# A change to a kernel

A Trainium2 kernel in raw Bass. Each change is traced through the code before it is run; then its result is given, and at the end why.

## The inputs

From the reference program:

~~~python
D_MODEL = 1024
BATCH = 1
SEQ = 256
DEPTH = 4
DEC_BATCH = 8
DEC_SEQ = 16
PAST_LEN = 128
CHUNK = 64
N_META = 16
N_MIXERS = 3
N_A = (DEPTH + N_MIXERS - 1) // N_MIXERS
N_B = (DEPTH + N_MIXERS - 2) // N_MIXERS
N_C = DEPTH // N_MIXERS
N_HEADS = 16
N_KV_HEADS = 4
HEAD_DIM = D_MODEL // N_HEADS
GROUP = N_HEADS // N_KV_HEADS
IDX_HEADS = 8
IDX_DIM = 64
TOP_K_MAX = 256
Q_BLOCK = 128
NEG_INF = -1e30
N_BUCKETS = 32
MAX_DISTANCE = 128
D_RNN = D_MODEL
LRU_BLOCKS = 4
LRU_BLOCK = D_RNN // LRU_BLOCKS
CONV_B = 4
LRU_C = 8.0
CONV_C = 3
D_FF = -(-8 * D_MODEL // (3 * 256)) * 256
RMS_EPS = 1e-6
kernel_name = "hybrid_dsa_rglru_shortconv_stream_step"
~~~

The reference program's inputs, by name, type and shape:

~~~text
x_prompt: float32 [1, 256, 1024]
x_sample: float32 [8, 16, 1024]
cache_k: float32 [2, 8, 128, 4, 64]
cache_v: float32 [2, 8, 128, 4, 64]
cache_kidx: float32 [2, 8, 128, 64]
state_h: float32 [1, 8, 1024]
state_conv_b: float32 [1, 8, 3, 1024]
state_conv_c: float32 [1, 8, 2, 1024]
meta_tokens: float32 [16, 1024]
rel_bias: float32 [32, 16]
norm_mix: float32 [4, 1024]
norm_ffn: float32 [4, 1024]
norm_final: float32 [1024]
a_wq: float32 [2, 1024, 1024]
a_wk: float32 [2, 1024, 256]
a_wv: float32 [2, 1024, 256]
a_wo: float32 [2, 1024, 1024]
a_wiq: float32 [2, 1024, 512]
a_wik: float32 [2, 1024, 64]
a_wiw: float32 [2, 1024, 8]
b_wy: float32 [1, 1024, 1024]
b_by: float32 [1, 1024]
b_wx: float32 [1, 1024, 1024]
b_bx: float32 [1, 1024]
b_conv_w: float32 [1, 4, 1024]
b_conv_b: float32 [1, 1024]
b_wr: float32 [1, 4, 256, 256]
b_br: float32 [1, 1024]
b_wi: float32 [1, 4, 256, 256]
b_bi: float32 [1, 1024]
b_lam: float32 [1, 1024]
b_wo: float32 [1, 1024, 1024]
b_bo: float32 [1, 1024]
c_win: float32 [1, 1024, 3072]
c_conv_w: float32 [1, 3, 1024]
c_wo: float32 [1, 1024, 1024]
f_wg: float32 [4, 1024, 2816]
f_wu: float32 [4, 1024, 2816]
f_wd: float32 [4, 2816, 1024]
~~~

## The kernel

This version passes the check below. Parts that the changes do not touch are left out, as marked.

~~~python
from contextlib import ExitStack
import numpy as np
import concourse.bass as bass
from concourse import mybir
F32 = mybir.dt.float32
F32R = mybir.dt.float32r
BF16 = mybir.dt.bfloat16
ALU = mybir.AluOpType
ACT = mybir.ActivationFunctionType
D = 1024
CH = D // 128
META, SEQ = 16, 256
NP_TOK = META + SEQ
NB, NQ, PAST = 8, 16, 128
T = NP_TOK + NB * NQ
S0 = NP_TOK
DEPTH, FF = 4, 2816
FCH = FF // 128
HEADS, KVH, HD = 16, 4, 64
# ... lines 20 to 22 left out
KEYS_S = PAST + NQ
KEYS_A = META + 2 * CHUNK
KEYS_B = NP_TOK
TOPK_P, TOPK_S = 64, 36
ROUNDS_P = TOPK_P // 8
PAD_S = -TOPK_S % 8
ROUNDS_S = (TOPK_S + PAD_S) // 8
REL = NP_TOK - 1
RELW = REL + 128
TAKEN, INADM, DUMMY = -2.0 ** 127, -2.0 ** 126, 2.0 ** 126
MASKED = -1e30
RING = 4
AHEAD = 3
U_ATTN, U_REC, U_CONV, U_FFN = 25, 28, 32, 44 + 24
MIX = [U_ATTN, U_REC, U_CONV, U_ATTN]
UNIT0 = [sum(MIX[:l]) + l * U_FFN for l in range(DEPTH)]
NU = UNIT0[3] + MIX[3] + U_FFN
T_ATTN, T_REC, T_CONV, T_FFN = 25, 8 + 8 + 8, 24 + 8, 44 + 8
MIXT = [T_ATTN, T_REC, T_CONV, T_ATTN]
# ... lines 42 to 76 left out
def program(nc, w_all, x_t, params, consts, rel_t, st_b, st_h, st_c, ck_t, cki_t, cv,
            y_t, k_t, v_t, ki_t, h_o, cb_o, cc_o):
    ctx = ExitStack()
    with ctx:
# ... lines 81 to 99 left out
        def sem(name):
            return ctx.enter_context(nc.semaphore(name))
# ... lines 102 to 111 left out
        sq, sqsum, std, rstd = (sb(n, [128, T]) for n in ("sq", "sqsum", "std", "rstd"))
# ... lines 113 to 129 left out
        ident = cst[:, C_ID:C_ID + 128]
        R = Region(rh, hbytes)
        q_t = R.sb("q_t", [128, CH, SEQ])
        q_s = R.sb("q_s", [128, 2, NB + 1, 4, NQ])
        k_p = R.sb("k_p", [128, 2, NP_TOK])
        k_s = R.sb("k_s", [128, NB, 2, KEYS_S])
        v_tok = R.sb("v_tok", [128, 4, 256])
# ... lines 137 to 142 left out
        work = [R.sb("work_a", [128, KEYS_A]), R.sb("work_b", [128, KEYS_B]), R.sb("work_s", [128, KEYS_S + PAD_S])]
        mask = [R.sb("mask_a", [128, KEYS_A], BF16), R.sb("mask_b", [128, KEYS_B], BF16),
# ... lines 145 to 147 left out
        R = Region(rb, buf_bytes)
        v_f = R.sb("v_f", [128, 2, T])
# ... lines 150 to 158 left out
        R = Region(ra, buf_bytes)
        pt = [R.sb(f"pt{s}", [128, 3, 512]) for s in range(2)]
        v_n = R.sb("v_n", [16, NB, 256])
        R = Region(rtemp, 4 * T * 4)
        NL = 5
# ... lines 164 to 167 left out
        R = Region(rh, hbytes)
# ... lines 169 to 177 left out
        R = Region(rh, hbytes)
# ... lines 179 to 183 left out
        bank = [ctx.enter_context(nc.psum_tensor(f"bank{n}", [128, 512], F32)) for n in range(8)]
# ... lines 185 to 188 left out
        unit_used = sem("unit_used")
        evacuated = sem("evacuated")
# ... lines 191 to 211 left out
        aux_ready = sem("aux_ready")
        sc_done = sem("sc_done")
        relu_done = sem("relu_done")
        summed = sem("summed")
        wsum_done = sem("wsum_done")
        masks = sem("masks")
        vt_done, vt_ready = sem("vt_done"), sem("vt_ready")
# ... lines 219 to 257 left out
        def o_group(a, j):
            kind = quads[use[a][j]][0][0]
            if kind == "prompt" and j % 2 == 0:
                return None
            return (j // 2 if kind == "prompt" else 4 + j - 8)
# ... lines 263 to 300 left out
        def _(sp):
            def load(i, u, k):
# ... lines 303 to 305 left out
                src = w_all[u] if i is None else w_all[bass.ds(i * k + u, 1)].rearrange("o p n -> (o p) n")
                sp.dma_start(raw[:, s, :], src).then_inc(raw_in[s], 16)
# ... lines 308 to 317 left out
            for m in range(0, CH, 2):
                sp.wait_ge(y_ready, m + 2)
                sp.dma_start(y_t[:, m:m + 2, :], x[:, m:m + 2, META:T]).then_inc(y_out, 16)
            sp.wait_ge(y_out, 16 * CH // 2)
        @block.gpsimd
        def _(pool):
# ... lines 324 to 326 left out
            def load_core(a):
                pool.dma_start(bias_p[:], bass.AP(scratch.tensor, offset=REL - (META + 128),
                                                  ap=[[RELW - 1, 128], [128 * RELW, HEADS], [1, NP_TOK]])).then_inc(in_bias, 16)
                for pr in range(2):
                    pool.dma_start(bias_s[:, pr, :], bass.AP(scratch.tensor, offset=8 * pr * 128 * RELW + REL - PAST,
                                   ap=[[128 * RELW, 8], [RELW - 1, NQ], [1, KEYS_S]])).then_inc(in_bias, 16)
                    pool.dma_start(bias_m[:, pr, :], bass.AP(scratch.tensor, offset=8 * pr * 128 * RELW + REL,
                                   ap=[[128 * RELW, 8], [RELW - 1, NQ], [1, META]])).then_inc(in_bias, 16)
# ... lines 335 to 340 left out
            def squares(n, m, tile):
                if tile is not None:
                    pool.wait_ge(evacuated, tile + 1)
# ... lines 344 to 352 left out
            def histories(rows, first, step_, width, n):
                v = rows[:, :, first - width:first]
                return bass.AP(v.tensor, offset=v.offset, ap=[list(v.ap[0]), list(v.ap[1]), [step_, n], [1, width]])
            def recurrent(l):
                pool.wait_ge(unit_used, UNIT0[l])
# ... lines 358 to 371 left out
                def restart(m):
                    pool.wait_ge(decays, 2 * m + 2)
                    first = a_r[:, m, S0:T].rearrange("p (b q) -> p b q", b=NB)[:, :, 0]
# ... lines 375 to 389 left out
                for what in (restart, scale, merge):
                    for m in range(0 if what is merge else 4, CH):
# ... lines 392 to 408 left out
            for l in range(DEPTH):
                if l in LAYER_OF_A:
                    a = LAYER_OF_A.index(l)
                    if a:
                        pool.wait_ge(unit_used, UNIT0[l])
                        pool.memset(w_blk[:], 0.0).then_inc(pool_set, 1)
                        load_keys(a)
                        load_core(a)
                    pool.wait_ge(aux_ready, 3 * a + 1)
                    pool.dma_start(ki_t[a], kiw[0:64, :]).then_inc(out_sem, 16)
                    pool.wait_ge(evacuated, TILE0[l] + 9)
                    pool.dma_start(k_t[a][:, :, 0:NP_TOK], k_p[:]).then_inc(out_sem, 16)
                    for pr in range(2):
                        pool.dma_start(k_t[a][:, pr, NP_TOK:T].rearrange("p (b q) -> p b q", b=NB),
# ... lines 423 to 428 stand in the diff
                    recurrent(l)
                if l == 2:
                    pool.wait_ge(conv_ready, 3 * CH)
                    pool.tensor_copy(hist_c[:], histories(ce, CC_P, CC_S, 2, 1 + NB)).then_inc(hist, 1)
                    pool.wait_ge(hist, 2)
                    pool.dma_start(cc_o, hist_c[:]).then_inc(out_sem, 16)
                for m in range(CH):
# ... lines 436 to 441 left out
        def _(pe):
            def unit(i, u, k, blocks, rhs, c0, ps, first, last, fed_from=None, cols=128, off=0, done=True):
                s = u % RING
                pe.wait_ge(lo_ready, aff(i, k, u + 1))
                hi, lo = rhs
                out = ps[0:cols, 0:T - c0]
                for n, (b, kc) in enumerate(blocks):
                    if fed_from is not None:
                        pe.wait_ge(fed, fed_from + kc + 1)
                    wh, wl = (w[:, s, b * 128:b * 128 + cols] for w in (w_hi, w_lo))
                    pe.matmul(out, wh, hi[:, kc, c0:T], start=(first and n == 0), stop=False)
                    pe.matmul(out, wh, lo[:, kc, c0:T], start=False, stop=False)
                    mm = pe.matmul(out, wl, hi[:, kc, c0:T], start=False, stop=(last and n == len(blocks) - 1))
                if done:
                    mm.then_inc(unit_used, 1)
            def bank_free(i, k, tile):
                if tile >= 4:
                    pe.wait_ge(evacuated, aff(i, k, tile - 3))
            full = [(b, b) for b in range(8)]
            def sum_squares(n):
# ... lines 462 to 464 left out
                pe.matmul(bank[4][:, 0:T], ones[:], sqsum[:], start=True, stop=True).then_inc(ss_done, 1)
            def project(l, u0, t0, n4, rhs, c0, fed_from, norm=None):
                if norm is not None:
                    for j in range(4):
                        bank_free(None, 0, t0 + j)
                        unit(None, u0 + j, 0, full, rhs, c0, bank[(t0 + j) % 4], True, True, fed_from if j == 0 else None)
# ... lines 471 to 473 left out
                with pe.Fori(0, n4) as i:
                    for j in range(4):
                        bank_free(i, 4, t0 + j)
                        unit(i, u0 + j, 4, full, rhs, c0, bank[(t0 + j) % 4], True, True,
                             fed_from if j == 0 else None)
            def ffn(l):
                u0, t0 = UNIT0[l] + MIX[l], TILE0[l] + MIXT[l]
                project(l, u0, t0, 44 // 4, (a_hi, a_lo), C0[l], FED[l]["ffn"], 2 * l + 1)
                u0, t0 = u0 + 44, t0 + 44
                with pe.Fori(0, 2) as i:
                    for j in range(4):
                        bank_free(i, 4, t0 + j)
                        for w in range(3):
                            blocks = [(b, 8 * w + b) for b in range(8) if 8 * w + b < FCH]
                            unit(i, u0 + 3 * j + w, 12, blocks, (h_hi, h_lo), C0[l], bank[(t0 + j) % 4],
                                 w == 0, w == 2, FED[l]["hid"] if j == 0 else None)
            def attention(l, a):
                u0, t0 = UNIT0[l], TILE0[l]
# ... lines 492 to 508 stand in the diff
                    pe.wait_ge(in_small, 64)
                pe.matmul(bank[4][:, 0:T], cst[0:64, C_DUP:C_DUP + 128], kiw[0:64, :], start=True, stop=True)
                for n, c in enumerate((META, META + 128, S0)):
                    mm = pe.transpose(bank[5][:, 8 * n:8 * n + 8], kiw[64:72, c:c + 128], cst[64:72, C_ID + 64:C_ID + 72])
                mm.then_inc(aux_done, 1)
                proj(3)
                pe.wait_ge(aux_ready, 3 * a + 2)
                pe.matmul(bank[5][:, 64:72], w_exp[:], cst[:, C_BSEL:C_BSEL + 8], start=True, stop=True).then_inc(aux_done, 1)
                proj(4)
                pe.wait_ge(aux_ready, 3 * a + 3)
# ... lines 519 to 522 left out
                pe.wait_ge(evacuated, t0 + 5)
                def score_bank(r):
                    r += 24 * a
                    if r >= 2:
                        pe.wait_ge(relu_done, r - 1)
                    return bank[6 + r % 2]
                def stream_sum(b):
                    pe.wait_ge(relu_done, 24 * a + 6 * (b // 2) + 4 + b % 2 + 1)
                    pe.matmul(bank[4][:, 0:KEYS_S], w_blk[:, b, :], relu_s[b % 2][:], start=(b == 0),
                              stop=(b == NB - 1)).then_inc(wsum_done, 1)
                for k in range(4):
                    proj(5 + k)
                    for n in range(4):
                        h, t = (4 * k + n) % 8, (4 * k + n) // 8
                        ps, base, keys = score_bank(6 * k + n), 64 * (h % 2), (KEYS_A, KEYS_B)[t]
                        c = META + 128 * t
                        pe.matmul(ps[:, 0:keys], qi_t[base:base + 64, h // 2, c - META:c - META + 128], ki_p[base:base + 64, 0:keys],
                                  start=True, stop=True).then_inc(sc_done, 1)
                    for n in range(2):
                        b = 2 * k + n
                        ps = score_bank(6 * k + 4 + n)
                        for par_ in range(2):
                            base = 64 * par_
                            mm = pe.matmul(ps[base:base + 64, 0:KEYS_S],
                                           qi_s[base:base + 64, b].rearrange("p h q -> p (h q)"),
                                           ki_s[base:base + 64, b, :], start=True, stop=True)
                        mm.then_inc(sc_done, 1)
                        if k:
# ... lines 551 to 570 stand in the diff
                quad_of = [j for j, q in enumerate(use[a]) for _ in quads[q]]
                def stream_q(gp, b, base):
                    return q_s[base:base + 64, gp, b].rearrange("p r q -> p (r q)")
                def logits(n):
                    kind, gp, what = items[n]
                    N = IB[a] + n
                    if n >= 2:
                        pe.wait_ge(lg_ready, N - 1)
                    ps = lbank[n % 2]
                    if kind == "prompt":
                        t, gi, r = what
                        keys, base, c = (KEYS_A, KEYS_B)[t], 64 * gi, META + 128 * t
                        pe.matmul(ps[:, 0:keys], ident_b[:], mask[t][:, 0:keys], start=True, stop=False)
                        mm = pe.matmul(ps[:, 0:keys], q_t[base:base + 64, 4 * gp + r, c - META:c - META + 128],
                                       k_p[base:base + 64, gp, 0:keys], start=False, stop=True)
                    elif kind == "sample":
                        b = what
                        pe.matmul(ps[:, 0:KEYS_S], sel_b[:, b, :], mask[2][:, 0:KEYS_S], start=True, stop=True)
                        for gi in range(2):
                            base = 64 * gi
                            mm = pe.matmul(ps[base:base + 64, 0:KEYS_S], stream_q(gp, b, base),
                                           k_s[base:base + 64, b, gp, :], start=False, stop=True, skip_group_check=True)
                    else:
                        for gi in range(2):
                            base = 64 * gi
                            mm = pe.matmul(ps[base:base + 64, 0:META], stream_q(gp, NB, base),
                                           k_p[base:base + 64, gp, 0:META], start=True, stop=True)
                    mm.then_inc(lg_done, 1)
                def turn(n):
# ... lines 600 to 602 left out
                    if n == 0:
                        pe.wait_ge(vt_ready, 2 * (a + 1))
# ... lines 605 to 611 left out
                    for c, keys, i in kt_of(use[a][j]):
                        ps, col = (small_bank(j), 128 * r) if i == 2 else (bank[2 + r // 2], 256 * i + 128 * (r % 2))
                        mm = pe.transpose(ps[0:keys, col:col + 128], lg[n % NL][:, c:c + keys], ident)
                    mm.then_inc(tr_done, 1)
                def values(j):
# ... lines 617 to 625 left out
                    ps = bank[5 + og % 2]
                    if kind == "prompt":
                        _, gp, (t, gi, _) = quads[use[a][j]][0]
                        base, g = 64 * gi, 2 * gp + gi
                        for i, (_, keys, tile) in enumerate(kts):
                            mm = pe.matmul(ps[base:base + 64, :], v_tok[0:keys, (0, 1, 3)[tile], 64 * g:64 * g + 64],
                                           p[0:keys, tile, :], start=(i == 0), stop=(i == len(kts) - 1))
                    else:
                        if kind == "sample" and og in (4,):
                            pe.wait_ge(in_vnew, 16 * NB * (a + 1))
                        for n, (_, gp, b) in enumerate(quads[use[a][j]]):
                            for gi in range(2):
                                base, g = 64 * gi, 2 * gp + gi
                                cols = slice(128 * n + base, 128 * n + base + 64)
                                out = ps[base:base + 64, 64 * n:64 * n + 64]
                                if kind == "sample":
                                    pe.matmul(out, v_c[:, b, 64 * g:64 * g + 64], p[:, 0, cols], start=True, stop=False)
                                    mm = pe.matmul(out, v_n[:, b, 64 * g:64 * g + 64], p[0:NQ, 2, cols], start=False, stop=True)
                                else:
                                    mm = pe.matmul(out, v_tok[0:META, 3, 64 * g:64 * g + 64], p[0:META, 2, cols], start=True, stop=True)
                    mm.then_inc(pv_done, 1)
# ... lines 647 to 691 left out
        def _(act):
# ... lines 693 to 700 left out
            def split(i, k, u):
                if i is None and u >= NU:
                    return
                s = u % RING
                if u >= RING:
                    act.wait_ge(unit_used, aff(i, k, u - RING + 1))
                act.wait_ge(raw_in[s], aff(i, 4 * k, 16 * (u // RING + 1)))
                nc.scalar.activation(w_hi[:, s, :], raw[:, s, :], ACT.Copy).then_inc(hi_ready, 1)
            def normed(n, m, tile, dst, g):
                if tile is not None:
                    act.wait_ge(evacuated, tile + 1)
                nc.scalar.activation(dst[:, m, :], x[:, m, :], ACT.Copy, scale=par[:, g, m:m + 1]).then_inc(xhi, 1)
# ... lines 713 to 716 left out
            def rms(n):
# ... lines 718 to 721 left out
                nc.scalar.activation(std[:], bank[4][:, 0:T], ACT.Sqrt, bias=eps_c[:], scale=1.0 / D).then_inc(std_ready, 1)
# ... lines 723 to 728 left out
            def ffn(l):
                u0, t0, c0 = UNIT0[l] + MIX[l], TILE0[l] + MIXT[l], C0[l]
# ... lines 731 to 733 left out
                with act.Fori(0, FCH // 2) as i:
                    for j in range(2):
                        split(i, 4, u0 + 2 * j + AHEAD)
                        split(i, 4, u0 + 2 * j + 1 + AHEAD)
                        act.wait_ge(evacuated, aff(i, 4, t0 + 2 * j + 1))
                        nc.scalar.activation(silu_s[:, c0:T], gate_s[:, c0:T], ACT.Silu).then_inc(silu_ready, 1)
                        act.wait_ge(hid_ready, aff(i, 2, FCH * l + j + 1))
                        dst = h_hi[:, bass.ds(i * 2 + j, 1), c0:T].rearrange("p o t -> p (o t)")
                        nc.scalar.activation(dst, hid_s[:, c0:T], ACT.Copy).then_inc(hid_hi, 1)
# ... lines 743 to 745 left out
            def attention(l, a):
# ... lines 747 to 751 left out
                for k in range(4):
                    split(None, 0, u0 + 5 + k + AHEAD)
                    for n in range(6):
                        r = 24 * a + 6 * k + n
                        act.wait_ge(sc_done, r + 1)
                        if n < 4:
# ... lines 758 to 761 left out
                            dst = relu_p[s % 2][:, 0:keys]
                        else:
                            b = 8 * a + 2 * k + n - 4
                            if b >= 2:
                                act.wait_ge(wsum_done, b - 1)
                            keys = KEYS_S
                            dst = relu_s[b % 2][:]
                        nc.scalar.activation(dst, bank[6 + r % 2][:, 0:keys], ACT.Relu).then_inc(relu_done, 1)
# ... lines 770 to 776 left out
                for n in range(len(items) + 8):
                    if n < len(items):
                        kind, gp, what = items[n]
                        keys = (KEYS_A, KEYS_B)[what[0]] if kind == "prompt" else KEYS_S if kind == "sample" else META
# ... lines 781 to 785 left out
                    for j, e in enumerate(ends):
                        q = use[a][j]
                        if int(e) + 2 == n:
# ... lines 789 to 792 left out
                            if w:
                                nc.scalar.activation(pt[j % 2][:, 0:w, 256:512],
                                                     bank[3][:, 0:256 * w].rearrange("p (t c) -> p t c", t=w), ACT.Copy).then_inc(pt_act, 1)
                            cols = slice(0, 128 * len(quads[q]))
                            nc.scalar.activation(pt[j % 2][0:META, 2, cols], small_bank(j)[0:META, cols], ACT.Copy).then_inc(pt_act, 1)
                        if int(e) + 5 == n and o_group(a, j) is not None:
                            og = o_group(a, j)
# ... lines 800 to 802 left out
                            src, dst = out_views(a, j, b_hi)
                            nc.scalar.activation(dst, src, ACT.Copy).then_inc(o_hi, 1)
                residual(l, [(u0 + 17 + m, u0 + 18 + m) for m in range(CH)], t0 + 17, a_hi, P_NFFN + l)
            def recurrent(l):
                u0, t0 = UNIT0[l], TILE0[l]
                c4, nc4 = par2[:, 2, :], par2[:, 3, :]
                def gelu(m):
                    act.wait_ge(evacuated, t0 + rec_unit("y", m)[1] + 1)
                    nc.scalar.activation(y_b[:, m, :], y_b[:, m, :], ACT.Gelu_apprx_tanh, bias=par[:, P_BY, m:m + 1]).then_inc(gelu_ready, 1)
                def biased(m):
                    act.wait_ge(evacuated, t0 + rec_unit("x", m)[1] + 1)
                    for v in (xe[:, m, 3:XC_P], xe[:, m, XC_P:XCW].rearrange("p (b w) -> p b w", b=NB)[:, :, 3:XC_S]):
                        nc.scalar.activation(v, v, ACT.Identity, bias=par[:, P_BX, m:m + 1]).then_inc(xb_ready, 1)
                def high(m):
                    act.wait_ge(conv_ready, m + 1)
                    nc.scalar.activation(b_hi[:, m, :], xc[:, m, :], ACT.Copy).then_inc(conv_hi, 1)
                def gate(w):
                    act.wait_ge(unit_used, u0 + rec_unit("g", w)[0] + 1)
                    for half in range(2):
                        m = 2 * w + half
                        for g, dst in enumerate((a_r, ti)):
                            nc.scalar.activation(dst[:, m, :], bank[4 + 2 * half + g][:, 0:T], ACT.Tanh, bias=par2[:, g, m:m + 1],
# ... lines 825 to 829 left out
                def decay(m):
# ... lines 831 to 835 left out
                                         scale=nc4[:, m:m + 1]).then_inc(decays, 1)
                def root(m):
                    act.wait_ge(q_ready, m + 1)
                    nc.scalar.activation(qq[:, m, :], qq[:, m, :], ACT.Sqrt, scale=0.25).then_inc(sqrt_ready, 1)
                def merged_high(m):
                    act.wait_ge(yh_ready, m + 1)
                    nc.scalar.activation(b_hi[:, m, :], y_b[:, m, :], ACT.Copy).then_inc(hy_hi, 1)
                nc8 = par2[:, 4, :]
# ... lines 844 to 850 stand in the diff
                          [(gelu, 7), (merged_high, 5), (merged_high, 6), (merged_high, 7)]]
                for k in range(len(REC)):
                    split(None, 0, u0 + k + AHEAD)
                    if k == 0:
                        rms(2 * l)
                        table(ACT.Exp)
                    for what, m in behind[k]:
                        what(m)
                residual(l, [(u0 + 20 + m, u0 + 21 + m) for m in range(CH)], t0 + 16, a_hi, P_NFFN + l)
            def conv(l):
                u0, t0 = UNIT0[l], TILE0[l]
                rms(2 * l)
                for m in range(CH):
                    for j in range(3):
                        split(None, 0, u0 + 3 * m + j + AHEAD)
                    act.wait_ge(gated, m + 1)
                    nc.scalar.activation(b_hi[:, m, :], hid_s[:], ACT.Copy).then_inc(conv_hi, 1)
                residual(l, [(u0 + 24 + m, u0 + 25 + m) for m in range(CH)], t0 + 24, a_hi, P_NFFN + l)
            act.wait_ge(pool_set, 1)
# ... lines 870 to 877 stand in the diff
            attention(0, 0)
            ffn(0)
            recurrent(1)
            ffn(1)
            conv(2)
            ffn(2)
            attention(3, 1)
# ... lines 885 to 887 left out
        def _(dve):
            steps = [0]
            def chain(ins):
                steps[0] += 1
                ins.then_inc(step, 1)
                dve.wait_ge(step, steps[0])
            def split(i, k, u):
                if i is None and u >= NU:
                    return
                s = u % RING
                dve.wait_ge(hi_ready, aff(i, k, u + 1))
                nc.vector.tensor_tensor(w_lo[:, s, :], raw[:, s, :], w_hi[:, s, :].bitcast(F32), ALU.subtract).then_inc(lo_ready, 1)
            nhi = [0]
            def normed(m, src_hi, dst, g):
                nhi[0] += 1
                dve.wait_ge(xhi, nhi[0])
                nc.vector.scalar_tensor_tensor(out=dst[:, m, :], in0=x[:, m, :], scalar=par[:, g, m:m + 1],
                                               in1=src_hi[:, m, :].bitcast(F32), op0=ALU.mult, op1=ALU.subtract).then_inc(fed, 1)
            def rms(n):
                dve.wait_ge(std_ready, n + 1)
                nc.vector.reciprocal(rstd[:], std[:]).then_inc(rstd_ready, 1)
                dve.wait_ge(rstd_ready, n + 1)
            def scaled(dst, ps, c0=0, rows=128, src=None):
                src = ps[0:rows, 0:T - c0] if src is None else src
                return nc.vector.tensor_tensor(dst, src, rstd[0:rows, c0:T], ALU.mult)
            def residual(l, u_end, tile, c0, dst, g, bias=None):
                for m in range(CH):
                    lo, hi = u_end[m]
                    for u in range(lo, hi):
                        split(None, 0, u + AHEAD)
                    dve.wait_ge(unit_used, hi)
                    ps = bank[(tile + m) % 4][:, 0:T - c0]
                    xm = x[:, m, c0:T]
                    if bias is None:
                        nc.vector.tensor_tensor(xm, ps, xm, ALU.add).then_inc(evacuated, 1)
                    else:
                        nc.vector.scalar_tensor_tensor(out=xm, in0=ps, scalar=bias[:, m:m + 1], in1=xm,
                                                       op0=ALU.add, op1=ALU.add).then_inc(evacuated, 1)
                    if dst is not None:
                        normed(m, dst[0], dst[1], g)
            def ffn(l):
                u0, t0, c0 = UNIT0[l] + MIX[l], TILE0[l] + MIXT[l], C0[l]
                rms(2 * l + 1)
                with dve.Fori(0, FCH // 2) as i:
                    for j in range(2):
                        split(i, 4, u0 + 2 * j + AHEAD)
                        split(i, 4, u0 + 2 * j + 1 + AHEAD)
                        dve.wait_ge(unit_used, aff(i, 4, u0 + 2 * j + 1))
                        scaled(gate_s[:, c0:T], bank[(t0 + 2 * j) % 4], c0).then_inc(evacuated, 1)
                        dve.wait_ge(unit_used, aff(i, 4, u0 + 2 * j + 2))
                        scaled(up_s[:, c0:T], bank[(t0 + 2 * j + 1) % 4], c0).then_inc(evacuated, 1)
                        dve.wait_ge(evacuated, aff(i, 4, t0 + 2 * j + 2))
                        dve.wait_ge(silu_ready, aff(i, 2, FCH * l + j + 1))
                        dve.wait_ge(fed, aff(i, 2, FED[l]["hid"] + j))
                        nc.vector.tensor_tensor(hid_s[:, c0:T], silu_s[:, c0:T], up_s[:, c0:T], ALU.mult).then_inc(hid_ready, 1)
                        dve.wait_ge(hid_hi, aff(i, 2, FCH * l + j + 1))
                        m = bass.ds(i * 2 + j, 1)
                        one = lambda h: h[:, m, c0:T].rearrange("p o t -> p (o t)")
                        nc.vector.tensor_tensor(one(h_lo), hid_s[:, c0:T], one(h_hi).bitcast(F32), ALU.subtract).then_inc(fed, 1)
                u0, t0 = u0 + 44, t0 + 44
                residual(l, [(u0 + 3 * m, u0 + 3 * m + 3) for m in range(CH)], t0, c0,
                         (a_hi, a_lo) if l < DEPTH - 1 else None, P_NMIX + l + 1)
            def attention(l, a):
                u0, t0 = UNIT0[l], TILE0[l]
                c0 = C0[l]
                def tile(j):
                    split(None, 0, u0 + j + AHEAD)
                    dve.wait_ge(unit_used, u0 + j + 1)
                    return bank[(t0 + j) % 4]
                ps = tile(0)
                rms(2 * l)
                scaled(kiw[0:72, :], ps, rows=72).then_inc(evacuated, 1)
                def indexer_q(j):
                    ps = tile(1 + j)
                    nc.vector.tensor_tensor(qi_t[:, j, :], ps[:, META:S0], rstd[:, META:S0], ALU.mult)
                    nc.vector.tensor_tensor(qi_s[:, :, j, :], streams(ps[:, S0:T]), streams(rstd[:, S0:T]), ALU.mult).then_inc(evacuated, 1)
                streams = lambda v: v.rearrange("p (b q) -> p b q", b=NB)
                indexer_q(0)
                dve.wait_ge(aux_done, 2 * a + 1)
                chain(nc.vector.tensor_scalar(w_tok[:].rearrange("p t h -> p (t h)"), bank[5][:, 0:24], float(np.float32(IH ** -0.5)), None, ALU.mult))
                nc.vector.tensor_copy(ki_p[:], bank[4][:, 0:NP_TOK]).then_inc(aux_ready, 1)
                for par_ in range(2):
                    ins = nc.vector.tensor_tensor(
# ... lines 971 to 973 left out
                ins.then_inc(aux_ready, 1)
                nc.vector.tensor_copy(ki_s[:, :, PAST:KEYS_S], bank[4][:, S0:T].rearrange("p (b q) -> p b q", b=NB)).then_inc(step, 1)
# ... lines 976 to 980 left out
                nc.vector.tensor_tensor(
                    diag, cst[:, C_D16:C_D16 + 16].rearrange("p (o q) -> p o q", o=1).to_broadcast([128, NB, NQ]),
                    bank[5][:, 64:72].rearrange("p (b o) -> p b o", o=1).to_broadcast([128, NB, NQ]), ALU.mult).then_inc(aux_ready, 1)
                indexer_q(2)
                indexer_q(3)
                for k in range(4):
                    ps = tile(5 + k)
                    if k < 2:
                        nc.vector.tensor_tensor(k_p[:, k, :], ps[:, 0:S0], rstd[:, 0:S0], ALU.mult)
                        nc.vector.tensor_tensor(k_s[:, :, k, PAST:KEYS_S], ps[:, S0:T].rearrange("p (b q) -> p b q", b=NB),
                                                rstd[:, S0:T].rearrange("p (b q) -> p b q", b=NB), ALU.mult).then_inc(evacuated, 1)
                    else:
                        scaled(v_f[:, k - 2, :], ps).then_inc(evacuated, 1)
                    for n in range(4):
# ... lines 995 to 997 left out
                        dve.wait_ge(relu_done, 24 * a + 6 * k + n + 1)
                        w = work[t][:, 0:keys]
                        src = relu_p[s % 2][:, 0:keys]
                        if h == 0:
                            nc.vector.tensor_scalar(w, src, w_tok[:, t, 0:1], None, ALU.mult).then_inc(summed, 1)
                        else:
                            nc.vector.scalar_tensor_tensor(out=w, in0=src, scalar=w_tok[:, t, h:h + 1], in1=w,
                                                           op0=ALU.mult, op1=ALU.add).then_inc(summed, 1)
                        dve.wait_ge(summed, s + 1)
                for t in range(2):
# ... lines 1008 to 1025 stand in the diff
                    dve.wait_ge(step, steps[0])
                    for t in live:
# ... lines 1028 to 1042 stand in the diff
                dve.wait_ge(in_bias, 96 * (a + 1))
                def logits(n):
                    kind, gp, what = items[n]
                    N = IB[a] + n
                    dve.wait_ge(lg_done, N + 1)
                    if n >= NL:
                        dve.wait_ge(tr_done, N - NL + 1)
                    if kind == "prompt":
# ... lines 1051 to 1053 left out
                    elif kind == "sample":
                        keys, bias = KEYS_S, bias_s[:, gp, :]
                    else:
                        keys, bias = META, bias_m[:, gp, :]
                    nc.vector.tensor_tensor_reduce(lg[n % NL][:, 0:keys], lbank[n % 2][:, 0:keys], bias, -1.0, 3.0e38,
                                                   ALU.add, ALU.min, nmx[:, n % 8:n % 8 + 1]).then_inc(lg_ready, 1)
                def normalise(n):
                    kind, gp, what = items[n]
                    keys = (KEYS_A, KEYS_B)[what[0]] if kind == "prompt" else KEYS_S if kind == "sample" else META
                    dve.wait_ge(ex_done, IB[a] + n + 1)
                    b8 = n % 8
                    chain(nc.vector.reciprocal(rinv[:, b8:b8 + 1], esum[:, b8:b8 + 1]))
                    nc.vector.tensor_scalar(lg[n % NL][:, 0:keys], lg[n % NL][:, 0:keys], rinv[:, b8:b8 + 1], None,
                                            ALU.mult).then_inc(pn_ready, 1)
                for n in range(len(items) + 8):
                    if n < len(items):
                        logits(n)
                    if 1 <= n <= len(items):
                        normalise(n - 1)
                    for j, e in enumerate(ends):
                        w = wide(use[a][j])
                        if e == n and w:
                            dve.wait_ge(tr_done, IB[a] + e - 1)
                            if j >= 2:
# ... lines 1078 to 1084 stand in the diff
                            nc.vector.tensor_tensor(dst, src, hi.bitcast(F32), ALU.subtract).then_inc(o_ready, 1)
                residual(l, [(u0 + 17 + m, u0 + 18 + m) for m in range(CH)], t0 + 17, c0, (a_hi, a_lo), P_NFFN + l)
            def recurrent(l):
                u0, t0 = UNIT0[l], TILE0[l]
                rows = lambda v: v.rearrange("p (b w) -> p b w", b=NB)
                def copy_out(k, kind, m):
                    if kind == "g":
                        return
                    dve.wait_ge(unit_used, u0 + k + 1)
                    ps = bank[(t0 + rec_unit(kind, m)[1]) % 4]
                    if kind == "y":
                        scaled(y_b[:, m, :], ps).then_inc(evacuated, 1)
                    else:
                        nc.vector.tensor_tensor(xe[:, m, 3:XC_P], ps[:, 0:S0], rstd[:, 0:S0], ALU.mult)
                        nc.vector.tensor_tensor(rows(xe[:, m, XC_P:XCW])[:, :, 3:XC_S], rows(ps[:, S0:T]), rows(rstd[:, S0:T]),
                                                ALU.mult).then_inc(evacuated, 1)
                def taps(m):
# ... lines 1102 to 1105 left out
                    for k in (1, 2):
                        chain(nc.vector.scalar_tensor_tensor(out=cv[:, 0:n], in0=xe[:, m, k:k + n], scalar=cw(k),
                                                             in1=cv[:, 0:n], op0=ALU.mult, op1=ALU.add))
                    nc.vector.scalar_tensor_tensor(out=xc[:, m, 0:S0], in0=xe[:, m, 3:XC_P], scalar=cw(3), in1=cv[:, 0:S0],
                                                   op0=ALU.mult, op1=ALU.add)
                    nc.vector.scalar_tensor_tensor(out=rows(xc[:, m, S0:T]), in0=rows(xe[:, m, XC_P:XCW])[:, :, 3:XC_S], scalar=cw(3),
                                                   in1=rows(cv[:, XC_P:XCW])[:, :, 0:NQ], op0=ALU.mult, op1=ALU.add).then_inc(conv_ready, 1)
# ... lines 1113 to 1117 left out
                def recur(m):
# ... lines 1119 to 1123 left out
                    first = rows(xc[:, m, S0:T])[:, :, 0]
                    nc.vector.tensor_tensor(first, first, h0a[:, m, :], ALU.add).then_inc(tail, 1)
                    dve.wait_ge(tail, 3 * m + 2)
                    chain(nc.vector.tensor_tensor_scan(qq[:, m, :], a_r[:, m, :], u, 0.0, ALU.mult, ALU.add))
                    nc.vector.tensor_copy(small[:, 0:1, m], qq[:, m, S0 - 1:S0])
                    nc.vector.tensor_copy(small[:, 1:9, m], rows(qq[:, m, S0:T])[:, :, NQ - 1]).then_inc(tail, 1)
# ... lines 1130 to 1137 left out
                for k, (kind, m) in enumerate(REC):
                    split(None, 0, u0 + k + AHEAD)
# ... lines 1140 to 1145 left out
            def conv(l):
                u0, t0 = UNIT0[l], TILE0[l]
                rms(2 * l)
                nc.vector.memset(ce[:, :, 0:2], 0.0)
                rows = lambda v: v.rearrange("p (b w) -> p b w", b=NB)
                for m in range(CH):
                    nc.vector.tensor_copy(rows(ce[:, m, CC_P:CCW])[:, :, 0:2], stc[:, m, :, :])
                for m in range(CH):
                    for j, dst in enumerate((gate_s, up_s, cb_s)):
                        split(None, 0, u0 + 3 * m + j + AHEAD)
                        dve.wait_ge(unit_used, u0 + 3 * m + j + 1)
                        scaled(dst[:], bank[(t0 + 3 * m + j) % 4]).then_inc(evacuated, 1)
                    dve.wait_ge(evacuated, t0 + 3 * m + 3)
                    nc.vector.tensor_tensor(ce[:, m, 2:CC_P], gate_s[:, 0:S0], up_s[:, 0:S0], ALU.mult).then_inc(conv_ready, 1)
                    nc.vector.tensor_tensor(rows(ce[:, m, CC_P:CCW])[:, :, 2:CC_S], rows(gate_s[:, S0:T]), rows(up_s[:, S0:T]),
# ... lines 1161 to 1164 left out
                    chain(nc.vector.tensor_scalar(cc1[:, 0:n], ce[:, m, 0:n], cw(0), None, ALU.mult))
                    chain(nc.vector.scalar_tensor_tensor(out=cc1[:, 0:n], in0=ce[:, m, 1:1 + n], scalar=cw(1), in1=cc1[:, 0:n],
                                                         op0=ALU.mult, op1=ALU.add))
                    nc.vector.scalar_tensor_tensor(out=cc2[:, 0:S0], in0=ce[:, m, 2:CC_P], scalar=cw(2), in1=cc1[:, 0:S0],
                                                   op0=ALU.mult, op1=ALU.add)
                    chain(nc.vector.scalar_tensor_tensor(out=rows(cc2[:, S0:T]), in0=rows(ce[:, m, CC_P:CCW])[:, :, 2:CC_S], scalar=cw(2),
                                                         in1=rows(cc1[:, CC_P:CCW])[:, :, 0:NQ], op0=ALU.mult, op1=ALU.add))
# ... lines 1172 to 1177 left out
            def constants():
                dve.wait_ge(in_small, 64)
                lam = par[:, P_LAM, :]
                s = lambda k: small[:, k, :]
                chain(nc.vector.tensor_scalar(s(0), lam, -1.0, None, ALU.mult))
                nc.vector.tensor_tensor(s(1), s(0), lam, ALU.max).then_inc(set_up, 1)
                nc.vector.tensor_scalar(par2[:, 0, :], par[:, P_BR, :], 0.5, None, ALU.mult)
                nc.vector.tensor_scalar(par2[:, 1, :], par[:, P_BI, :], 0.5, None, ALU.mult)
                chain(nc.vector.tensor_copy(ident_b[:], ident))
                nc.vector.tensor_copy(
                    sel_b[:].rearrange("p b (r q) -> p b r q", r=8),
                    bass.AP(cst[:].tensor, offset=cst[:, C_ID:C_ID + 128].offset,
                            ap=[list(cst[:].ap[0]), [NQ, NB], [0, 8], [1, NQ]])).then_inc(consts_made, 1)
            def softplus():
                s = lambda k: small[:, k, :]
                dve.wait_ge(set_up, 2)
                chain(nc.vector.tensor_scalar(s(3), s(2), 2.0, None, ALU.add))
                chain(nc.vector.reciprocal(s(3), s(3)))
                chain(nc.vector.tensor_tensor(s(4), s(2), s(3), ALU.mult))
                chain(nc.vector.tensor_tensor(s(5), s(4), s(4), ALU.mult))
                chain(nc.vector.tensor_scalar(s(6), s(5), 1.0 / 17, 1.0 / 15, ALU.mult, ALU.add))
                for k in (13, 11, 9, 7, 5, 3, 1):
                    chain(nc.vector.tensor_tensor(s(6), s(6), s(5), ALU.mult))
                    chain(nc.vector.tensor_scalar(s(6), s(6), 1.0 / k, None, ALU.add))
                chain(nc.vector.tensor_tensor(s(6), s(6), s(4), ALU.mult))
                chain(nc.vector.tensor_scalar(s(6), s(6), 8.0, None, ALU.mult))
                chain(nc.vector.tensor_scalar(s(7), s(0), 0.0, 4.0, ALU.max, ALU.mult))
                chain(nc.vector.tensor_tensor(par2[:, 2, :], s(6), s(7), ALU.add))
                chain(nc.vector.tensor_scalar(par2[:, 3, :], par2[:, 2, :], -1.0, None, ALU.mult))
# ... lines 1207 to 1214 stand in the diff
            attention(0, 0)
            softplus()
            ffn(0)
            recurrent(1)
            ffn(1)
            conv(2)
            ffn(2)
# ... lines 1222 to 1224 left out
            for m in range(CH):
                nc.vector.scalar_tensor_tensor(out=x[:, m, META:T], in0=x[:, m, META:T], scalar=par[:, P_NFIN, m:m + 1],
                                               in1=rstd[:, META:T], op0=ALU.mult, op1=ALU.mult).then_inc(y_ready, 1)
# ... lines 1228 to 1231 left out
def _units(a):
    units = []
    for l in range(DEPTH):
        s = l // 3
        if l % 3 == 0:
            first = np.zeros((D, 128), np.float32)
            first[:, 0:64], first[:, 64:72] = a["a_wik"][s], a["a_wiw"][s]
            wq = a["a_wq"][s].reshape(D, HEADS, HD)[:, HEAD_OF].reshape(D, D)
            wo = a["a_wo"][s].reshape(HEADS, HD, D)[HEAD_OF].reshape(D, D)
            units += [_tiles(w) for w in (first, a["a_wiq"][s], a["a_wk"][s], a["a_wv"][s], wq, wo)]
        elif l % 3 == 1:
# ... lines 1243 to 1258 left out
def kernel(**inputs):
# ... lines 1260 to 1273 left out
    ins = {
# ... lines 1275 to 1282 left out
        "ck_t": a["cache_k"].reshape(n_a, NB, PAST, 2, 2, HD).transpose(0, 4, 5, 3, 1, 2).reshape(n_a, 128, 2, NB, PAST),
# ... lines 1284 to 1309 left out
~~~

## The check

Each version is built for the chip and then run in the instruction-level simulator with its race detector on. The run must end, and the outputs must be finite and agree with the reference within bounds. A version can fail by a data race, a semaphore race, a deadlock, NaN or inf, wrong values, a read of memory that it has not written, or a refusal by the build. The simulator fills memory that was never written with NaN and refuses most reads of bytes that still belong to an earlier tile. The race detector takes semaphore waits and drains, with what follows from them, as order. Queue order serves between TensorE's matmuls and transposes, except in the row-tile case below; on another engine it does not order a compute instruction's write after an earlier compute instruction's read, whatever the distance. It also counts as data races, when nothing orders them, two engines on one PSUM bank and 32-partition quadrant, reads included; two matmuls from different row tiles of one tiling mode into one bank and quadrant; and two Pool instructions in which different Q7 cores both read or both write the same 16 partitions, the cores being counted from each operand's start partition. A wait on an engine's compute instruction covers its earlier compute instructions. Most reads of SBUF or PSUM bytes last written under another tensor's name are refused, padding included.

## Change 1, to the kernel above

~~~diff
--- before.py
+++ after.py
@@ -423,6 +423,7 @@
                                        k_s[:, :, pr, PAST:KEYS_S]).then_inc(out_sem, 16)
                     pool.dma_start(v_t[a], v_f[:]).then_inc(out_sem, 16)
                     pool.wait_ge(vt_ready, 2 * (a + 1))
+                    pool.wait_ge(unit_used, UNIT0[l] + 17)
                     for b in range(NB):
                         pool.dma_start(v_n[:, b, :], v_tok[NQ * b:NQ * b + NQ, 2, :]).then_inc(in_vnew, 16)
                 if l == 1:
@@ -492,17 +493,17 @@
                 inp = (a_hi, a_lo)
                 f = FED[l]["in"]
                 c0 = C0[l]
-                def proj(j, cols=128):
+                def proj(j, cols=128, c0=0):
                     bank_free(None, 0, t0 + j)
-                    unit(None, u0 + j, 0, full, inp, 0, bank[(t0 + j) % 4], True, True,
+                    unit(None, u0 + j, 0, full, inp, c0, bank[(t0 + j) % 4], True, True,
                          f if j == 0 else None, cols)
                 proj(0, 72)
                 if a:
                     sum_squares(2 * l)
                 proj(1)
-                proj(2)
                 if not a:
                     sum_squares(2 * l)
+                proj(2)
                 pe.wait_ge(evacuated, t0 + 1)
                 pe.wait_ge(rstd_ready, 2 * l + 1)
                 if a == 0:
@@ -551,20 +552,24 @@
                             stream_sum(b - 2)
                 stream_sum(6)
                 stream_sum(7)
-                with pe.Fori(0, 2) as i:
-                    for j in range(4):
-                        bank_free(i, 4, t0 + 9 + j)
-                        unit(i, u0 + 9 + j, 4, full, inp, c0, bank[(t0 + 9 + j) % 4], True, True)
+                def values_by_token():
+                    pe.wait_ge(evacuated, t0 + 9)
+                    pe.wait_ge(aux_ready, 3 * (a + 1))
+                    pe.wait_ge(relu_done, 24 * (a + 1))
+                    for n, (c, rows) in enumerate(((META, 128), (META + 128, 128), (S0, 128), (0, META))):
+                        for ch in range(2):
+                            col = 256 * (n % 2) + 128 * ch
+                            mm = pe.transpose(bank[5 + n // 2][0:rows, col:col + 128], v_f[:, ch, c:c + rows], ident)
+                        if n % 2:
+                            mm.then_inc(vt_done, 1)
+                for m in range(8):
+                    proj(9 + m, c0=c0)
+                    if m == 0:
+                        values_by_token()
                 pe.wait_ge(evacuated, t0 + 17)
                 pe.wait_ge(masks, 3 * (a + 1))
                 if a == 0:
                     pe.wait_ge(consts_made, 1)
-                for n, (c, rows) in enumerate(((META, 128), (META + 128, 128), (S0, 128), (0, META))):
-                    for ch in range(2):
-                        mm = pe.transpose(bank[2 + n // 2][0:rows, 256 * (n % 2) + 128 * ch:256 * (n % 2) + 128 * ch + 128],
-                                          v_f[:, ch, c:c + rows], ident)
-                    if n % 2:
-                        mm.then_inc(vt_done, 1)
                 lbank = [bank[0], bank[1]]
                 items = [it for q in use[a] for it in quads[q]]
                 starts = np.cumsum([0] + [len(quads[q]) for q in use[a]])
@@ -844,7 +849,7 @@
                 behind = [[(biased, 0)], [(biased, 1)], [(biased, 2), (high, 0)], [(biased, 3), (high, 1)],
                           [(biased, 4), (high, 2)], [(gate, 0), (high, 3)], [(biased, 5), (high, 4), (decay, 0)],
                           [(biased, 6), (decay, 1)], [(gate, 1), (high, 5)], [(biased, 7), (high, 6), (decay, 2)],
-                          [(decay, 3)], [(high, 7)] + [(root, m) for m in range(4)] + [(gate, 2)], [(decay, 4), (decay, 5)],
+                          [(decay, 3)], [(high, 7), (gate, 2)] + [(root, m) for m in range(4)], [(decay, 4), (decay, 5)],
                           [(gate, 3)], [(decay, 6), (decay, 7)], [(root, m) for m in range(4, 8)],
                           [(gelu, m) for m in range(4)], [(gelu, 4), (merged_high, 0), (merged_high, 1), (gelu, 5)],
                           [(merged_high, 2), (merged_high, 3), (gelu, 6), (merged_high, 4)],
@@ -870,8 +875,8 @@
             table(ACT.Sqrt)
             act.wait_ge(in_par, 16)
             for m in range(CH):
-                if m < AHEAD:
-                    split(None, 0, m)
+                if m in (0, 4, 6):
+                    split(None, 0, (0, 4, 6).index(m))
                 if m % 2 == 0:
                     act.wait_ge(in_x[m // 2], 16)
                 normed(None, m, None, a_hi, P_NMIX)
@@ -1008,18 +1013,10 @@
                     c = META + CHUNK * (2 * t + 1)
                     chain(nc.vector.memset(work[t][0:64, c:c + CHUNK], INADM))
                 chain(nc.vector.memset(work[2][:, KEYS_S:KEYS_S + PAD_S], DUMMY))
-                for m in range(8):
-                    ps = tile(9 + m)
-                    def queries(dst, src, r):
-                        return nc.vector.scalar_tensor_tensor(out=dst, in0=src, scalar=HD ** -0.5, in1=r, op0=ALU.mult, op1=ALU.mult)
-                    if not c0:
-                        queries(q_s[:, m // 4, NB, m % 4, :], ps[:, 0:META], rstd[:, 0:META])
-                    queries(q_t[:, m, :], ps[:, META - c0:S0 - c0], rstd[:, META:S0])
-                    queries(q_s[:, m // 4, 0:NB, m % 4, :], streams(ps[:, S0 - c0:T - c0]), streams(rstd[:, S0:T])).then_inc(evacuated, 1)
-                    if m == 0:
-                        dve.wait_ge(wsum_done, NB * (a + 1))
-                        chain(nc.vector.tensor_copy(work[2][:, 0:KEYS_S], bank[4][:, 0:KEYS_S]))
-                    live = [0, 1] + ([2] if m < ROUNDS_S else [])
+                def queries(dst, src, r):
+                    return nc.vector.scalar_tensor_tensor(out=dst, in0=src, scalar=HD ** -0.5, in1=r, op0=ALU.mult, op1=ALU.mult)
+                def take(m):
+                    live = [0, 1] + ([2] if 1 <= m <= ROUNDS_S else [])
                     for t in live:
                         nc.vector.max(top8[:, t, :], work[t][:]).then_inc(step, 1)
                         steps[0] += 1
@@ -1028,15 +1025,31 @@
                         nc.vector.match_replace(work[t][:], top8[:, t, :], work[t][:], TAKEN).then_inc(step, 1)
                         steps[0] += 1
                     dve.wait_ge(step, steps[0])
-                for t in range(3):
-                    nc.vector.tensor_scalar(mask[t][:], work[t][:], TAKEN, MASKED, ALU.not_equal, ALU.mult).then_inc(masks, 1)
-                if a == 0:
-                    constants()
-                dve.wait_ge(vt_done, 2 * a + 1)
-                nc.vector.tensor_copy(v_tok[:, 0:2, :].rearrange("p t c -> p (t c)"), bank[2][:]).then_inc(vt_ready, 1)
-                dve.wait_ge(vt_done, 2 * a + 2)
-                nc.vector.tensor_copy(v_tok[:, 2, :], bank[3][:, 0:256])
-                nc.vector.tensor_copy(v_tok[0:META, 3, :], bank[3][0:META, 256:512]).then_inc(vt_ready, 1)
+                def masks_made():
+                    for t in range(3):
+                        nc.vector.tensor_scalar(mask[t][:], work[t][:], TAKEN, MASKED, ALU.not_equal, ALU.mult).then_inc(masks, 1)
+                take(0)
+                for m in range(8):
+                    ps = tile(9 + m)
+                    if not c0:
+                        queries(q_s[:, m // 4, NB, m % 4, :], ps[:, 0:META], rstd[:, 0:META])
+                    queries(q_t[:, m, :], ps[:, META - c0:S0 - c0], rstd[:, META:S0])
+                    queries(q_s[:, m // 4, 0:NB, m % 4, :], streams(ps[:, S0 - c0:T - c0]), streams(rstd[:, S0:T])).then_inc(evacuated, 1)
+                    if m == 0:
+                        dve.wait_ge(wsum_done, NB * (a + 1))
+                        chain(nc.vector.tensor_copy(work[2][:, 0:KEYS_S], bank[4][:, 0:KEYS_S]))
+                    if m == 1:
+                        dve.wait_ge(vt_done, 2 * a + 1)
+                        nc.vector.tensor_copy(v_tok[:, 0:2, :].rearrange("p t c -> p (t c)"), bank[5][:]).then_inc(vt_ready, 1)
+                        dve.wait_ge(vt_done, 2 * a + 2)
+                        nc.vector.tensor_copy(v_tok[:, 2, :], bank[6][:, 0:256])
+                        nc.vector.tensor_copy(v_tok[0:META, 3, :], bank[6][0:META, 256:512]).then_inc(vt_ready, 1)
+                    if m + 1 < ROUNDS_P:
+                        take(m + 1)
+                    elif a == 0:
+                        constants()
+                    if m + 2 == ROUNDS_P:
+                        masks_made()
                 items = [it for q in use[a] for it in quads[q]]
                 ends = [int(e) for e in np.cumsum([len(quads[q]) for q in use[a]]) - 1]
                 lbank = [bank[0], bank[1]]
@@ -1078,7 +1091,7 @@
                                 dve.wait_ge(pv_done, QB[a] + j - 1)
                             nc.vector.tensor_copy(pt[j % 2][:, 0:w, 0:256],
                                                   bank[2][:, 0:256 * w].rearrange("p (t c) -> p t c", t=w)).then_inc(pt_dve, 1)
-                        if e + 5 == n and o_group(a, j) is not None:
+                        if e + 6 == n and o_group(a, j) is not None:
                             dve.wait_ge(o_hi, OB[a] + o_group(a, j) + 1)
                             src, dst = out_views(a, j, b_lo)
                             _, hi = out_views(a, j, b_hi)
@@ -1207,8 +1220,8 @@
                 chain(nc.vector.tensor_scalar(par2[:, 4, :], par2[:, 2, :], -2.0, None, ALU.mult))
             dve.wait_ge(in_par, 16)
             for m in range(CH):
-                if m < AHEAD:
-                    split(None, 0, m)
+                if m in (0, 4, 6):
+                    split(None, 0, (0, 4, 6).index(m))
                 if m % 2 == 0:
                     dve.wait_ge(in_x[m // 2], 16)
                 normed(m, a_hi, a_lo, P_NMIX)
~~~

### Trace

1. Hunks in diff order.
   - Pool: adds `pool.wait_ge(unit_used, UNIT0[l] + 17)` before the `v_n` DMAs.
   - PE: `proj` gains `c0`; for `a == 0`, `sum_squares` moves before `proj(2)`.
   - PE: the `Fori` over units 9..16 becomes eight `proj(9 + m, c0=c0)`. The transposes of `v_f` move behind the first of them, from banks 2/3 to banks 5/6.
   - ACT recurrent: `(gate, 2)` moves before the four roots.
   - ACT and DVE start: units 0, 1, 2 are split at m = 0, 4, 6.
   - DVE attention: the top-k rounds become `take`, the masks `masks_made`; `v_tok` copies happen at m = 1, `constants()` at m = 7.
   - DVE: the `b_lo` step moves from `e + 5` to `e + 6`.

2. Pool wait. `v_n` is laid out in `Region(ra, buf_bytes)` next to `pt`; the printed lines do not show which buffer `ra` otherwise holds, but the projections' `a_hi`/`a_lo` are the likely one. Could the DMAs, now released by an earlier `vt_ready`, overwrite operands that units 11..16 still read? Units of the layer before the output projection are 9 + 8 = 17, and each ends in `mm.then_inc(unit_used, 1)`. The value `UNIT0[l] + 17` is reached only when unit `u0 + 16` completes, which covers earlier matmuls. No cycle results: PE asks for `in_vnew` only in `values`, after all 17 units.

3. `proj` with `c0`. For m = 0: `bank_free` waits `evacuated >= t0 + 6`, and the unit writes `bank[(t0+9) % 4]`, width `T - c0`, at most 400 columns. For m = 7: tile `t0 + 16`, wait `t0 + 13`. These match `aff(i, 4, ...)` of the old loop, and `fed_from` stays None there. The default `c0=0` keeps tiles 0..8 at full width.

4. `sum_squares` earlier for a = 0. It writes `bank[4]` and raises `ss_done`; its waits are left out. `proj(2)` now waits additionally for `sqsum`. The printed part of `squares` waits on `evacuated` only with a tile given, and for a = 1 the same call already stands ahead of `proj(1)`. `ss_done` only comes sooner for ACT's `rms`. No printed line makes `sqsum` depend on unit 2.

5. Banks 5 and 6 as transpose targets. Question: does another engine still read them?
   - Bank 5: the aux transposes' columns 0:24 are read by the chained `w_tok` instruction, and columns 64:72 by the DVE instruction whose `.then_inc(aux_ready, 1)` is the layer's third. `pe.wait_ge(aux_ready, 3 * (a + 1))` covers both.
   - Bank 6: the scores alternate over banks 6 and 7, read by ACT with `relu_done`; 24 per layer. `pe.wait_ge(relu_done, 24 * (a + 1))` orders all of them. This also separates the 64-row score matmuls from the 128-row transposes, so row tiles cannot meet in a quadrant.
   - Source: `v_f` chunks are evacuated as tiles 7 and 8, so `evacuated >= t0 + 9` is the right value.
   - `ident` comes from `cst`, awaited at `pe.wait_ge(in_small, 64)`.

6. Columns: n = 0,1 fill bank 5 at 0, 128, 256, 384. n = 2 fills bank 6 columns 0:256 with 128 rows; n = 3 fills columns 256:512 on rows 0:16. DVE reads `bank[5][:]`, `bank[6][:, 0:256]` and `bank[6][0:META, 256:512]`: exactly the bytes written. `vt_done` rises at n = 1 and n = 3, so bank 5 is read only while PE may be in bank 6, and `2 * a + 2` opens bank 6.

7. Later use: `ps = bank[5 + og % 2]` in `values`. PE's first turn waits `vt_ready >= 2 * (a + 1)`; the second increment follows the bank 6 copies and covers the bank 5 copy. Turns precede values, so the copies are finished. The removed use of banks 2 and 3 takes no needed wait away: `evacuated >= t0 + 17` still stands before the logits and tile transposes.

8. Is there a cycle between DVE at m = 1 and PE? DVE waits unit `u0 + 10`, hence PE has passed `values_by_token` already. That function waits `evacuated t0 + 9`, `aux_ready` and `relu_done`, all earlier on DVE and ACT. DVE's `take(0)` precedes `tile(9)`, but the weights of units 9..11 were split during k = 1..3 with `AHEAD = 3`, so PE is not starved.

9. Rounds by hand. `ROUNDS_P = 8`: `take(0)` and then `take(1)`..`take(7)` at m = 0..6, eight in all. `PAD_S = 4`, `ROUNDS_S = 5`: `work[2]` is live for m = 1..5, five rounds. Its first use, `take(1)`, follows the chained copy from `bank[4]` (after `wsum_done`) and the chained `DUMMY` memset. `masks_made` runs at m = 6, after `take(7)` ended in `dve.wait_ge(step, steps[0])`. Three increments, as PE expects in `masks >= 3 * (a + 1)`.

10. `constants()` at m = 7 for a = 0: the `elif` is reached only when m + 1 = 8. It runs once, raising `consts_made` before PE's wait matters, and after `evacuated` reached `t0 + 17`. `softplus` still follows the attention. `ident_b` and `sel_b` are thus made before the logits.

11. `(gate, 2)` before the roots. It waits `unit_used` for the unit of g2, which by the list is unit 11. Could that unit need `sqrt_ready`? It needs its weight split, made three units ahead, its banks, freed by gate 1, and chunks of `b_hi`/`b_lo`, whose `high` calls already precede. DVE's schedule is left out; the printed lines show no path from `root` to unit 11. Data of `qq` and of the gates is per chunk, with chunks 4, 5 for the gate and 0..3 for the roots.

12. Start splits: ACT and DVE use the same positions, so `hi_ready`, `lo_ready` and `xhi` keep matching counts. At m = 4 DVE waits `hi_ready >= 2`, which ACT gives at its m = 4 without needing DVE; both then reach split 2 at m = 6. Unit numbers below `RING` need no `unit_used`.

13. `e + 6`: the last e is `len(items) - 1`, so n = `len + 5`, inside `len + 8`. ACT writes `b_hi` at `e + 5`; DVE waits `o_hi`, so both never read the bank together. Next use of that bank is two groups later. PE's `values` wait is left out, but with four items per sample group it comes about eight items after, beyond the one-item delay. The order of `o_ready` increments is unchanged.

14. Weighing: no printed line gives a conflict, a miscount or a cycle. The riskiest access is the transpose into bank 6 while scores might still be read, closed by `pe.wait_ge(relu_done, 24 * (a + 1))`; next is the `v_n` write, closed by the added `unit_used` wait. The remaining doubt is the unseen DVE schedule in `recurrent`. The version is expected to pass.

Verdict before the run: it passes the check (chance of passing: 86 in 100).

### Result

The version passed the check.

## Why change 1 passed

A near version read memory that it had not written, or went out of bounds:

~~~text
RuntimeError: Attempt to read data for sbuf tensor a_hi_50 (id: 7) accessed memory that's potentially conflicting with
  - v_n_115 (line 84, 
~~~

From that version to this one:

~~~diff
--- before.py
+++ after.py
@@ -424,4 +424,5 @@
                     pool.dma_start(v_t[a], v_f[:]).then_inc(out_sem, 16)
                     pool.wait_ge(vt_ready, 2 * (a + 1))
+                    pool.wait_ge(unit_used, UNIT0[l] + 17)
                     for b in range(NB):
                         pool.dma_start(v_n[:, b, :], v_tok[NQ * b:NQ * b + NQ, 2, :]).then_inc(in_vnew, 16)
~~~

The easiest break is the new early transposes. In the earlier kernel they stood after the query `Fori` and `pe.wait_ge(evacuated, t0 + 17)`, so `vt_ready` at `2 * (a + 1)` also meant that units 0 to 16 of the layer were finished. After the change the transposes follow `proj(9)`, and DVE raises `vt_ready` at m = 1, after unit 10 only. Units 11 to 16 may still have to read `inp = (a_hi, a_lo)`.

Pool's `v_n[:, b, :]` DMAs write into `Region(ra, buf_bytes)`. The near version lacked `pool.wait_ge(unit_used, UNIT0[l] + 17)` and was refused: a read of `a_hi_50` was "potentially conflicting with" `v_n_115`. The reader is likely a late query matmul; the message does not name it. The message shows that the two tensors share bytes, which the printed layout alone does not.

The added wait restores the lost order. Each unit ends in `mm.then_inc(unit_used, 1)`, so the value `UNIT0[l] + 17` is reached only when unit 16, the last query unit, completes. The deciding rule is the checker's: most reads of bytes last written under another tensor's name are refused.

The new transpose targets are safe too: `pe.wait_ge(aux_ready, 3 * (a + 1))` frees bank 5 and `pe.wait_ge(relu_done, 24 * (a + 1))` frees bank 6.

On a chip. No chip run of this version is shown, and a pass in the simulator leaves that open.

The trace in hindsight. The forecast was right. Step 2 decided it: it asked whether an earlier `vt_ready` lets the `v_n` DMAs overwrite operands of the remaining units, and closed it with 9 + 8 = 17 units. Its guess that `a_hi` or `a_lo` shares `ra` rested on left-out lines; the near run's message confirms it for `a_hi`. Step 11 rested on the unseen `rec_unit` and DVE schedule, and step 13 on the unseen wait in `values`; the pass settles both doubts for the simulator. Step 4 also left the waits of `sum_squares` unseen.

To carry over. When a producer's ready semaphore is moved earlier, list what its old, late position also guaranteed, above all for a buffer that shares bytes with operands still being read, and check that an explicit wait replaces it.
